# A change to a kernel

A Trainium2 kernel in raw Bass. Each change is traced through the code before it is run; then its result is given, and at the end why.

## The inputs

From the reference program:

~~~python
D_MODEL = 2048
BATCH = 1
SEQ = 256
DEPTH = 2
DEC_BATCH = 8
DEC_SEQ = 1
PAST_LEN = 2048
PAGE_SIZE = 128
MIX_WIDTH = D_MODEL
N_MEM = 256
MEM_HEADS = 4
MEM_HEAD_DIM = 128
MEM_WIDTH = MEM_HEADS * MEM_HEAD_DIM
TOK_WIDTH = MIX_WIDTH - MEM_WIDTH
FOX_HEAD_DIM = 128
FOX_HEADS = TOK_WIDTH // FOX_HEAD_DIM
RWKV_HEAD_DIM = 64
RWKV_HEADS = TOK_WIDTH // RWKV_HEAD_DIM
DECAY_LORA = 96
ICLR_LORA = 96
SHIFT_DIM = 3 * TOK_WIDTH + DECAY_LORA + ICLR_LORA
FOX_IN = 3 * TOK_WIDTH + FOX_HEADS + MEM_WIDTH + MIX_WIDTH
RWKV_IN = SHIFT_DIM + MEM_WIDTH + MIX_WIDTH
FOX_SPLITS = (TOK_WIDTH, 2 * TOK_WIDTH, 3 * TOK_WIDTH, 3 * TOK_WIDTH + FOX_HEADS, 3 * TOK_WIDTH + FOX_HEADS + MEM_WIDTH)
RWKV_SPLITS = (SHIFT_DIM, SHIFT_DIM + MEM_WIDTH)
SHIFT_SPLITS = (TOK_WIDTH, 2 * TOK_WIDTH, 3 * TOK_WIDTH, 3 * TOK_WIDTH + DECAY_LORA)
N_FOX_LAYERS = (DEPTH + 1) // 2
N_RWKV_LAYERS = DEPTH // 2
Q_BLOCK = 128
RMS_EPS = 1e-6
GN_EPS = 64e-5
NEG_INF = -1e30
~~~

The reference program's inputs, by name, type and shape:

~~~text
x_prompt: float32 [1, 256, 2048]
x_sample: float32 [8, 1, 2048]
cache_fox_k: float32 [1, 160, 128, 12, 128]
cache_fox_v: float32 [1, 160, 128, 12, 128]
cache_fox_logf: float32 [1, 160, 128, 12]
cache_mem_k: float32 [2, 8, 256, 4, 128]
cache_mem_v: float32 [2, 8, 256, 4, 128]
state_rwkv_wkv: float32 [1, 8, 24, 64, 64]
state_rwkv_shift: float32 [1, 8, 1, 4800]
page_table: int32 [8, 16]
mem_prompt: float32 [1, 256, 2048]
g_pre: float32 [2, 2048]
g_post: float32 [2, 2048]
g_mem: float32 [2, 2048]
w_mem: float32 [2, 2048, 1024]
w_o: float32 [2, 2048, 2048]
fox_w_in: float32 [1, 2048, 7180]
fox_b_f: float32 [1, 12]
rwkv_w_in: float32 [1, 2048, 7360]
rwkv_mu: float32 [1, 4800]
rwkv_w0: float32 [1, 1536]
rwkv_w_w2: float32 [1, 96, 1536]
rwkv_a0: float32 [1, 1536]
rwkv_w_a2: float32 [1, 96, 1536]
rwkv_k_k: float32 [1, 1536]
rwkv_k_a: float32 [1, 1536]
rwkv_r_k: float32 [1, 1536]
rwkv_ln_w: float32 [1, 1536]
rwkv_ln_b: float32 [1, 1536]
~~~

## The kernel

This version passes the check below. Parts that the changes do not touch are left out, as marked.

~~~python
from contextlib import ExitStack
import numpy as np
import concourse.bass as bass
from concourse import mybir
F32 = mybir.dt.float32
I32 = mybir.dt.int32
ALU = mybir.AluOpType
ACT = mybir.ActivationFunctionType
AX = mybir.AxisListType
P = 128
D = 2048
KT = D // P
# ... lines 13 to 189 left out
def trunk_step(nc, I, O):
    ctx = ExitStack()
    with ctx:
# ... lines 193 to 195 left out
        def sem(name):
            if name not in sems:
                sems[name] = ctx.enter_context(nc.semaphore(name))
            return sems[name]
# ... lines 200 to 231 left out
        psum = ctx.enter_context(nc.psum_tensor("psum", [P, 8, 512], F32))
# ... lines 233 to 253 left out
        S = r0.take(2, PAGES * FH)
# ... lines 255 to 437 left out
        def _(sp):
# ... lines 439 to 451 left out
            for u, (name, index, kind, first) in enumerate(UNITS):
# ... lines 453 to 474 left out
                if (kind, first) == ("wo", 2):
                    sp.wait_ge(sem("u_out"), 1)
# ... lines 477 to 592 left out
        def _(pe):
# ... lines 594 to 596 left out
                if t == 0:
                    pe.wait_ge(*unit_full(u))
                w = unit_at(u).rearrange("p (k n) -> p k n", k=KT)
                bank = m + 4 if 2 <= m < 4 else m % 2
                if bank < 2:
                    pe.wait_ge(sem("p_free"), m + 1)
                for k in range(KT):
                    last = mm(psum[:, bank, 0:n], w[:, k, t * P:(t + 1) * P], rhs[:, k, 0:n], start=(k == 0), stop=(k == KT - 1))
                last.then_inc(sem("p_done"), 1)
            def half_tile(m, half, rhs, n):
                u, t = m // 2, m % 2
                if half == 0:
                    if t == 0:
                        pe.wait_ge(*unit_full(u))
                    pe.wait_ge(sem("p_free"), m + 1)
                w = unit_at(u).rearrange("p (k n) -> p k n", k=KT)
                for k in range(8 * half, 8 * half + 8):
                    last = mm(psum[:, m % 2, 0:n], w[:, k, t * P:(t + 1) * P], rhs[:, k, 0:n], start=(k == 0), stop=(k == KT - 1))
                if half:
                    last.then_inc(sem("p_done"), 1)
            def first_tiles():
                for c in range(4):
                    pe.wait_ge(sem(f"proj_in{c}"), 16)
                    pe.wait_ge(sem("h_out"), c + 1)
                    for t in range(2):
                        w = wring[:, 0, :].rearrange("p (k n) -> p k n", k=KT)
                        for k in range(4 * c, 4 * c + 4):
                            last = mm(psum[:, t, 0:T], w[:, k, t * P:(t + 1) * P], hT[:, k, :], start=(k == 0), stop=(k == KT - 1))
                        if c == 3:
                            last.then_inc(sem("p_done"), 1)
            def lora_tiles():
                pe.wait_ge(sem("proj_in2"), 48)
                pe.wait_ge(sem("y_out"), 2 * FEW0)
                for k in range(KT):
                    pe.wait_ge(sem("h_out"), 8 + k + 1)
                    for t in range(2):
                        w = wring[:, 0, t * KT * LORA:(t + 1) * KT * LORA].rearrange("p (k n) -> p k n", k=KT)
                        last = mm(psum[0:LORA, 6 + t, 0:T], w[:, k, :], hT[:, k, :], start=(k == 0), stop=(k == KT - 1))
                        if k == KT - 1:
                            last.then_inc(sem("p_done"), 1)
                    if k == KT - 3:
                        for n, (out, total) in enumerate(((B, accg), (Wp, accx), (Xp, accxx))):
                            pe.wait_ge(sem("n_acc"), min(n + 4, 5))
                            mm(out[:, 0:T], ones, total, start=True, stop=True).then_inc(sem("n_ss"), 1)
            def memory_queries():
                for t in range(4):
                    m, slot = M_QM1 + t, 1 - t // 2
                    if t % 2 == 0:
                        pe.wait_ge(sem(f"proj_in{2 + slot}"), (64, 32)[slot])
                    w = wring[:, slot, :].rearrange("p (k n) -> p k n", k=KT)
                    pe.wait_ge(sem("p_free"), m + 1 if t >= 2 else M_LORA + 2)
                    for k in range(KT):
                        last = mm(psum[:, m % 2, 0:T], w[:, k, t % 2 * P:(t % 2 + 1) * P], hT[:, k, :], start=(k == 0), stop=(k == KT - 1))
                        if t == 3 and k in (3, 7, 11):
                            last.then_inc(sem("q_read"), 1)
                    last.then_inc(sem("p_done"), 1)
            def late_part(part):
                m, quarter = M_G1 + part // 4, part % 4
                v, t = part // 8, m % 2
                if quarter == 0:
                    if t == 0:
                        pe.wait_ge(*late_full(v))
                    pe.wait_ge(sem("p_free"), m + 1)
                w = gunit[:, v % 3, :].rearrange("p (k n) -> p k n", k=KT)
                for k in range(4 * quarter, 4 * quarter + 4):
                    last = mm(psum[:, m % 2, 0:T], w[:, k, t * P:(t + 1) * P], hT[:, k, :],
                              start=(k == 0), stop=(k == KT - 1))
                if quarter == 3:
                    last.then_inc(sem("p_done"), 1)
            def few_products(i):
                layer, v = FEW[i]
                a11, a12, a21, a22 = few_weights(i)
                b11, b12, b21, b22 = few_inputs()
                s1, s2, s3, s4 = (wsum[:, i % 2, n, :, :] for n in range(4))
                t1, t2, t3, t4 = (tsum[:, n, :, :] for n in range(4))
                pe.wait_ge(*few_full(i))
                if i >= 2:
                    pe.wait_ge(sem("y_out"), 2 * (i - 1))
                def product(q, w, x):
                    for k in range(KT // 2):
# ... lines 677 to 683 stand in the diff
                product(Q5, s1, t1)
                if i == FEW0:
                    pe.wait_ge(sem("u_out"), 5)
                product(Q2, a12, b21)
                pe.wait_ge(sem("t_sum"), 4 * layer + 2)
                pe.wait_ge(sem("w_sum"), 4 * i + 3)
                product(Q6, s2, t2).then_inc(sem("few_y"), 1)
                pe.wait_ge(sem("t_sum"), 4 * layer + 3)
                product(Q4, a22, t4)
                pe.wait_ge(sem("t_sum"), 4 * layer + 4)
                product(Q7, s3, t3).then_inc(sem("few_y"), 1)
                pe.wait_ge(sem("w_sum"), 4 * i + 4)
                product(Q3, s4, b22).then_inc(sem("p_done"), 2)
            def scores(o, keys, queries, causal):
                pe.wait_ge(sem("at_e"), o)
                for t in range(NT):
                    nk = P * (t + 1) if causal else NMEM
                    out = Xp[:, t * NPR:t * NPR + nk]
                    last = mm(out, queries[:, t * P:(t + 1) * P], keys[:, 0:nk], start=True, stop=not causal)
                    if causal:
                        h = o - MH
                        last = mm(out, ident[:, h:h + 1].to_broadcast([P, P]), dT[:, 0:nk], start=False, stop=True)
                last.then_inc(sem("at_s"), 1)
            def turn_weights(o, causal, Pw):
                pe.wait_ge(sem("at_p"), o + 1)
                pe.wait_ge(sem("at_pt"), o)
                for t in range(NT):
                    for kt_ in range(t + 1 if causal else NT):
                        last = nc.tensor.transpose(B[:, kt_ * NPR + t * P:kt_ * NPR + (t + 1) * P],
                                                   Pw[:, t, kt_ * P:(kt_ + 1) * P], ident)
                last.then_inc(sem("at_t"), 1)
            def weigh(o, values, causal, PTw):
                pe.wait_ge(sem("at_pt"), o + 1)
                pe.wait_ge(sem("at_o"), o)
                if causal:
                    mm(Y[:, 0:P], values[:, 0, :], PTw[:, 0, 0:P], start=True, stop=True)
                q0 = P if causal else 0
                mm(Y[:, q0:NPR], values[:, 0, :], PTw[:, 0, q0:NPR], start=True, stop=False)
                mm(Y[:, q0:NPR], values[:, 1, :], PTw[:, 1, q0:NPR], start=False, stop=True).then_inc(sem("at_y"), 1)
            def forget(n):
                if n == 0:
                    pe.wait_ge(sem("wf_in"), 16)
                    for k in range(KT):
                        if k % 4 == 0:
                            pe.wait_ge(sem("h_out"), 4 + k // 4 + 1)
                        last = mm(Y[0:FH, 0:T], wfb[:, k, :], hT[:, k, :], start=(k == 0), stop=(k == KT - 1))
                    last.then_inc(sem("f_mm"), 1)
                elif n == 1:
                    pe.wait_ge(sem("f_vec"), 2)
                    for t in range(NT):
                        last = nc.tensor.transpose(B[:, t * FH:(t + 1) * FH], fpT[:, t * P:(t + 1) * P], ident[0:FH, 0:FH])
                    last.then_inc(sem("f_mm"), 1)
                else:
                    pe.wait_ge(sem("f_act"), 3)
                    mm(Y[0:FH, 0:P], frow[:, 0, :], cst[:, C_TRI:C_TRI + P], start=True, stop=False)
                    mm(Y[0:FH, 0:P], frow[:, 1, :], ones, start=False, stop=True)
                    mm(Y[0:FH, P:2 * P], frow[:, 1, :], cst[:, C_TRI:C_TRI + P], start=True, stop=True).then_inc(sem("f_mm"), 1)
            def forget_rates(n):
                if n == 0:
                    pe.wait_ge(sem("pt_in"), 48)
                    pe.wait_ge(sem("qb_c"), WP_LF[0])
                    for h in range(FH):
                        last = mm((Wp, Xp, Vp)[h // 4][:, h % 4 * P:(h % 4 + 1) * P], LF[:, h:PAGE_W:FH], cst[:, C_REV:C_REV + P],
                                  start=True, stop=True)
                    last.then_inc(sem("lf_t"), 1)
                elif n == 2:
                    pe.wait_ge(sem("lf_fs"), 1)
                    for c in (1, 2, 0):
                        if c == 0:
                            pe.wait_ge(sem("qb_c"), WP_LF[1])
                        out, cols = (Wp, Xp, Vp)[c], slice(c * 512, (c + 1) * 512)
                        mm(out, cst[:, C_TRI:C_TRI + P], lfT[:, cols], start=True, stop=False)
                        mm(out, ones, Fs[:, cols], start=False, stop=True).then_inc(sem("d_t"), 1)
            def memory_sums():
                pe.wait_ge(sem("n_sq"), 2)
                mm(A[:, 0:NMEM], ones, oT[:, 0, 0:NMEM], start=True, stop=True).then_inc(sem("n_ss"), 1)
            def memory_rows(layer, h):
                pe.wait_ge(sem("p_free"), M_OF[f"m{layer}", MH + h] + 1 + 2)
                pe.wait_ge(sem(B_FREE["mr", layer, h][0]), B_FREE["mr", layer, h][1])
                for t in range(NT):
# ... lines 764 to 861 left out
                mm(A[:, 256:256 + nh], ones, ps[:, 0:nh], start=True, stop=True).then_inc(sem("sm_den"), 1)
# ... lines 863 to 911 left out
                    mm(A[:, 256:288], ones, ps1, start=True, stop=True).then_inc(sem("sm_den"), 1)
# ... lines 913 to 978 left out
            pe.wait_ge(sem("u_out"), 1)
# ... lines 980 to 1226 left out
        def _(act):
# ... lines 1228 to 1442 left out
            act.wait_ge(sem("u_out"), 1)
# ... lines 1444 to 1594 left out
            act.wait_ge(sem("u_out"), 5)
# ... lines 1596 to 1611 left out
        def _(dve):
# ... lines 1613 to 1731 left out
                                                       ALU.mult, ALU.add, S[:, n % 2, j * FH + h:j * FH + h + 1])
                    if k < FIRST:
                        last = first_scores(k, 2)
                last.then_inc(sem("k_used"), 1)
            def over_pages(n, buf):
                if STREAMS[n] == MS:
                    return buf.rearrange("p (t c) -> p c t", t=2)
                return buf.rearrange("p (g h) -> p h g", h=FH)
            def largest(n):
                dve.wait_ge(sem("k_used"), KST[n + 1])
                if STREAMS[n] == MS:
                    v_.tensor_reduce(mx[:, 0:32], SM.rearrange("p t c -> p c t"), AX.X, ALU.max).then_inc(sem("sm_mx"), 1)
                    return
                x, nw = STREAMS[n], PAGES * FH
                dve.wait_ge(sem("lf_d"), 3)
                ch.do(tt(S[:, n % 2, :], S[:, n % 2, :], DS[:, x * nw:(x + 1) * nw], ALU.add))
                v_.tensor_reduce(mx[:, 0:FH], over_pages(n, S[:, n % 2, :]), AX.X, ALU.max).then_inc(sem("sm_mx"), 1)
            def spread_largest(n):
                nh = 32 if STREAMS[n] == MS else FH
                dve.wait_ge(sem("sm_mt"), n + 1)
                ch.do(v_.tensor_reduce(m12[0:nh, :], A[0:nh, 0:P], AX.X, ALU.max))
                ts(dg[0:nh, 0:nh], ident[0:nh, 0:nh], m12[0:nh, 0:1], None, ALU.mult).then_inc(sem("sm_dg"), 1)
            def less_largest(n):
                dve.wait_ge(sem("sm_mb"), n + 1)
                if STREAMS[n] == MS:
                    tt(SM, SM, A[:, 256:288].unsqueeze(1).to_broadcast([P, 2, 32]), ALU.subtract).then_inc(sem("sm_sub"), 1)
                    return
                mb = A[:, 256:256 + FH]
                v_.tensor_copy(M1[:, :, STREAMS[n]:STREAMS[n] + 1].rearrange("p h a -> p (h a)"), mb)
                s3 = S[:, n % 2, :].rearrange("p (g h) -> p g h", h=FH)
                tt(s3, s3, mb.unsqueeze(1).to_broadcast([P, PAGES, FH]), ALU.subtract).then_inc(sem("sm_sub"), 1)
            def sums(n):
                dve.wait_ge(sem("sm_e"), n + 1)
                if STREAMS[n] == MS:
                    v_.tensor_reduce(ps[:, 0:32], PM[:, 0:64].rearrange("p (t c) -> p c t", t=2), AX.X, ALU.add).then_inc(sem("sm_ps"), 1)
                    return
                v_.tensor_reduce(ps[:, 0:FH], over_pages(n, Ps[:, n % 2, 0:PAGES * FH]), AX.X, ALU.add).then_inc(sem("sm_ps"), 1)
            def denominators(n):
                dve.wait_ge(sem("sm_den"), n + 1)
                if STREAMS[n] == MS:
                    v_.reciprocal(rdenM.rearrange("p m h -> p (m h)"), A[:, 256:288]).then_inc(sem("sm_done"), 1)
                else:
                    v_.tensor_copy(D1[:, :, STREAMS[n]:STREAMS[n] + 1].rearrange("p h a -> p (h a)"),
                                   A[:, 256:256 + FH]).then_inc(sem("sm_done"), 1)
            def merge():
                dve.wait_ge(sem("self_out"), 1)
                dve.wait_ge(sem("sm_done"), N_STREAMS - 1)
                ch.do(tt(mf, M1, fS, ALU.add))
                ch.do(tt(mall, mf, selfS, ALU.max))
                tt(e1, mf, mall, ALU.subtract)
                tt(e2, selfS, mall, ALU.subtract).then_inc(sem("mg_in"), 1)
                dve.wait_ge(sem("ov_c"), V_COPIES[-1])
                dve.wait_ge(sem("mg_e"), 1)
                tt(den, D1, e1, ALU.mult)
                ch.do(tt(num, o1, e1, ALU.mult))
                ch.do(tt(e1, vS, e2, ALU.mult))
                tt(den, den, e2, ALU.add)
                ch.do(tt(num, num, e1, ALU.add))
                ch.do(v_.reciprocal(den, den))
                ch.do(tt(oT[:, 0:FH, NPR:T], num, den, ALU.mult))
                dve.wait_ge(sem("gp_out"), 4)
                tt(gT[:, 0:FH, NPR:T], oT[:, 0:FH, NPR:T], gT[:, 0:FH, NPR:T], ALU.mult)
            def memory_outputs():
                dve.wait_ge(sem("sm_done"), N_STREAMS)
                dve.wait_ge(sem("ov_c"), V_COPIES[-1] + 4)
                ch.do(tt(oT[:, FH:KT, NPR:T], o1M.rearrange("p m h -> p h m"), rdenM.rearrange("p m h -> p h m"), ALU.mult))
            def memory_samples():
                n = N_STREAMS
                v_.memset(PM1[:, 64:96], 0.0)
                for j in range(NS):
                    dve.wait_ge(sem(f"k_full{j % 4}"), 16 * (K_FILLS + 4))
                    dve.wait_ge(sem("qb_c"), CST[-1] + j + 1)
                    for t in range(2):
                        for h in range(MH):
                            page = kpg[:, j, t * 512 + h * P:t * 512 + (h + 1) * P]
                            last = v_.tensor_tensor_reduce(page, page, qb1[:, j % 3, h * P:(h + 1) * P], 1.0, 0.0,
                                                           ALU.mult, ALU.add, SM1[:, t, 4 * j + h:4 * j + h + 1])
                    last.then_inc(sem("k_used"), 1)
                dve.wait_ge(sem("k_used"), NK + NS)
                v_.tensor_reduce(mx1, SM1.rearrange("p t c -> p c t"), AX.X, ALU.max).then_inc(sem("sm_mx"), 1)
# ... lines 1812 to 1823 stand in the diff
                rows4 = slice(4 * c, 4 * c + 4)
                dve.wait_ge(sem("p_free"), M_G1 + G1_ROWS[c] + 1 + 2)
                split = min(max(G1_KEPT, rows4.start), rows4.stop)
                for src, a, b in ((sg, rows4.start, split), (gT, split, rows4.stop)):
                    if a < b:
                        last = tt(gT[:, a:b, :], oT[:, a:b, :], src[:, a:b, :], ALU.mult)
                last.then_inc(sem("u_out"), 1)
            def input_sums(layer, part):
                b11, b12, b21, b22 = few_inputs()
                t1, t2, t3, t4 = (tsum[:, n, :, :] for n in range(4))
                done = lambda n: dve.wait_ge(sem("t_sum"), 4 * layer + n)
                if part == 0:
                    tt(t1, b12, b11, ALU.subtract).then_inc(sem("t_sum"), 1)
                    return
                done(1)
                tt(t2, b22, t1, ALU.subtract).then_inc(sem("t_sum"), 1)
                done(2)
                tt(t4, b21, t2, ALU.subtract).then_inc(sem("t_sum"), 1)
                tt(t3, b22, b12, ALU.subtract).then_inc(sem("t_sum"), 1)
            def weight_sums(i):
                layer, v = FEW[i]
                a11, a12, a21, a22 = few_weights(i)
                s1, s2, s3, s4 = (wsum[:, i % 2, n, :, :] for n in range(4))
                dve.wait_ge(*few_full(i))
                if layer == 0 or v >= 2:
                    dve.wait_ge(sem("p_done"), (M_WO0, M_WO1)[layer] + 2 * (v - 1))
                tt(s1, a21, a22, ALU.add).then_inc(sem("w_sum"), 1)
                tt(s3, a11, a21, ALU.subtract).then_inc(sem("w_sum"), 1)
                dve.wait_ge(sem("w_sum"), 4 * i + 1)
                tt(s2, s1, a11, ALU.subtract).then_inc(sem("w_sum"), 1)
                dve.wait_ge(sem("w_sum"), 4 * i + 3)
                tt(s4, a12, s2, ALU.subtract).then_inc(sem("w_sum"), 1)
            def joined(i):
                layer, v = FEW[i]
                y0, y1 = oT[:, 2 * v, :], oT[:, 2 * v + 1, :]
                q = lambda n: few_bank(i, n)
                dve.wait_ge(sem("few_y"), 2 * i + 1)
                ch.do(v_.tensor_copy(u1, q(Q1)))
                ch.do(tt(u2, u1, q(Q6), ALU.add))
                tt(y0[:, 0:TH], u1, q(Q2), ALU.add)
                dve.wait_ge(sem("few_y"), 2 * i + 2)
                ch.do(tt(u3, u2, q(Q7), ALU.add))
                tt(y1[:, 0:TH], u3, q(Q4), ALU.add)
                tt(y1[:, TH:T], u3, q(Q5), ALU.add).then_inc(sem("y_out"), 1)
                ch.do(tt(u4, u2, q(Q5), ALU.add))
                dve.wait_ge(sem("p_done"), (M_WO0, M_WO1)[layer] + 2 * v + 2)
                tt(y0[:, TH:T], u4, q(Q3), ALU.add).then_inc(sem("y_out"), 1)
            def few_units(layer):
                first = PLAIN0 if layer == 0 else 0
                for v in range(first, 8):
                    i = FEW.index((layer, v))
                    if v < 7:
                        weight_sums(i + 1)
                    for j in (2 * v - 2, 2 * v - 1) if v else ():
                        output_sums(layer, j)
                    joined(i)
                for j in () if layer else (14,):
                    output_sums(layer, j)
            def squares_of_x():
                for n in range(16):
                    x = xT[:, n, :]
                    if n == 0:
                        ch.do(tt(accxx, x, x, ALU.mult))
                    else:
                        ch.do(tt(prx, x, x, ALU.mult))
                        last = tt(accxx, accxx, prx, ALU.add)
                        if n == 15:
                            last.then_inc(sem("n_acc"), 1)
                        else:
                            ch.do(last)
            def output_sums(layer, j):
                nth, n = 16 * layer + j, TILES[layer][j]
                dve.wait_ge(sem("p_free"), (M_WO0, M_WO1)[layer] + j + 1 + 2)
                s, total = (sq0, sq1)[layer][:, j % 2, :], (acc0, acc1)[layer]
                if layer or j < 14:
                    last = v_.tensor_copy(total, s) if j == 0 else tt(total, total, s, ALU.add)
                if layer:
                    last.then_inc(sem("sq_used"), 1)
                    dve.wait_ge(sem("sq_used"), nth + 1)
                    if j == 13:
# ... lines 1904 to 1979 left out
            tt(gT[:, FH:KT, NPR:T], oT[:, FH:KT, NPR:T], gT[:, FH:KT, NPR:T], ALU.mult).then_inc(sem("u_out"), 1)
            dve.wait_ge(sem("u_out"), 1)
# ... lines 1982 to 2117 left out
                    tt(Ub, unit16, Nb, ALU.subtract)
                    tt(Tb, unit16, Nb.rearrange("p i t -> p t i"), ALU.subtract).then_inc(sem("fs_out"), 1)
                def diagonals():
                    dve.wait_ge(sem("fs"), FS * (o + 1))
                    on = masks[:, K_BM:K_BM + P].rearrange("p (b t) -> p b t", b=8).unsqueeze(1).to_broadcast([P, 8, 8, BLK])
                    tt(TU.rearrange("p q (u b t) -> p (q u) b t", u=2, b=8),
                       TUc.rearrange("p q u t -> p (q u) t").unsqueeze(2).to_broadcast([P, 8, 8, BLK]), on, ALU.mult)\
                        .then_inc(sem("tu16"), 1)
                def centred():
                    dve.wait_ge(sem("gn_y"), 2 * (o - 1) + 1)
                    stt(yT, Y[:, 0:T], -1.0 / 64, yT, ALU.mult, ALU.add).then_inc(sem("gn_in"), 1)
                def variances():
                    dve.wait_ge(sem("gn_y"), 2 * (o - 1) + 2)
                    ts(grn, Y[:, 0:T], 1.0 / 64, GN_EPS, ALU.mult, ALU.add).then_inc(sem("gn_ms"), 1)
                def normed():
                    dve.wait_ge(sem("gn_rt"), o)
                    ch.do(v_.reciprocal(grn, grn))
                    ch.do(stt(yT, yT, lnv[:, o - 1, 0:1], grn, ALU.mult, ALU.mult))
                    stt(oT[:, o - 1, :], yT, lnv[:, o - 1, 1:2], oT[:, o - 1, :], ALU.add, ALU.add).then_inc(sem("pair_done"), 1)
                if prepare and not solve:
                    dve.wait_ge(sem("at_o"), 2 * MH + FH)
                    v_.memset(WS, 0.0)
                    v_.memset(NM, 0.0).then_inc(sem("nm_zero"), 1)
                if prepare:
                    mix()
                    keys()
                if solve:
                    diagonals()
                if late and not prepare:
                    centred()
                if prepare:
                    decays()
                if late:
                    variances()
                if prepare:
                    normal_keys()
                    scaled()
                if solve:
                    level(0)
                if late:
                    normed()
                if prepare:
                    matrix(0)
                    matrix(1)
                if solve:
                    level(1)
                if prepare:
                    matrix(2)
                    matrix(3)
                    tt(zt, s3, bs(kk), ALU.mult).then_inc(sem("z_in"), 1)
                    ch.do(tt(s3, s3, bs(lw), ALU.mult))
                    dve.wait_ge(sem("z_y"), o + 2)
                    ch.do(tt(zt, x3(A), bs(bb), ALU.mult))
                    ch.do(tt(s3, s3, zt, ALU.subtract))
                    dve.wait_ge(sem("vb"), 64 * (o + 2))
                    ch.do(tt(zt, x3(Z[:, 1, :]), bs(km), ALU.mult))
                    tt(rh, r[:, NPR:T].unsqueeze(2).to_broadcast([P, NS, 2]),
                       blockones[:, 0:P:64].unsqueeze(1).to_broadcast([P, NS, 2]), ALU.mult)
                    tt(s3, s3, zt, ALU.add).then_inc(sem("ss_out"), 1)
                    blocks()
                    dve.wait_ge(sem("ys_y"), o + 2)
                    own_head = B[:, 0:2 * NS].rearrange("p (n c) -> p n c", c=4)
                    for h in range(2):
                        for t in range(2):
                            last = v_.tensor_copy(ys[64 * h:64 * h + 64, a, t:NS:2], own_head[64 * t:64 * t + 64, :, 2 * t + h])
                    last.then_inc(sem("prepared"), 1)
                else:
                    scaled_state()
                if solve:
                    dve.wait_ge(sem("y_y"), 2 * o + 2)
                    v_.tensor_copy(yT[:, 0:P], Y[:, P:2 * P])
                    v_.tensor_copy(yT[:, P:NPR], Wp[:, P:2 * P])
                    v_.tensor_copy(yT[:, NPR:T], ys[:, b, :]).then_inc(sem("gn_in"), 1)
                    dve.wait_ge(sem("pair_stored_p"), 16 * o)
                    dve.wait_ge(sem("st_in"), o + 1)
                    ch.do(tt(ST, S0p, Xp[:, 256 + P:512], ALU.add))
                    stt(ST, ST, sc4[:, b, 3:4], blockones, ALU.mult, ALU.mult).then_inc(sem("st_out"), 1)
            dve.wait_ge(sem("masks_in"), 16)
            for o in range(-1, RP + 1):
                turn_of(o)
# ... lines 2198 to 2206 stand in the diff
            gated(3)
            dve.wait_ge(sem("u_out"), 5)
            input_sums(1, 1)
            few_units(1)
            dve.wait_ge(sem("p_free"), M_WO1 + 16 + 2)
            dve.wait_ge(sem("n_rt"), 5)
            ch.do(v_.reciprocal(rs1, rs1))
            for k0, k1, on_pe in ADDED:
                if on_pe:
                    tt(oT[:, k0:k1, :], oT[:, k0:k1, :], rs1.unsqueeze(1).to_broadcast([P, k1 - k0, T]), ALU.mult)\
                        .then_inc(sem("y_normed"), 1)
                else:
                    residual(k0, k1, rs1).then_inc(sem("x_out"), 1)
_OUTS = {"yT": (P, KT * T), "mk": (2, P, MH * NMEM), "mv": (2, P, MH * NMEM), "fk": (P, FH * T), "fv": (P, FH * T),
         "lf": (FH, T), "sh": (P, SHT * 9), "wp": (RP, P, P), "ws": (RP, P, NS * 64)}
def kernel(**inputs):
    import concourse.bacc as bacc
    from concourse.bass_utils import run_bass_kernel_spmd as run
    x = {k: np.asarray(v) for k, v in inputs.items()}
    def tiles(a):
        return a.reshape(-1, P, a.shape[1]).transpose(1, 0, 2)
    def units(w, cols=U):
        n = w.shape[1] // cols
        return w.reshape(KT, P, n, cols).transpose(2, 1, 0, 3).reshape(n, P, KT * cols)
    def columns(a):
        return a.reshape(-1, P).T
    A_ = {}
    A_["consts"], A_["masks"] = shape_constants()
    A_["xT"] = tiles(np.concatenate([x["x_prompt"][0], x["x_sample"][:, 0]], 0).T)
    A_["memT"] = tiles(x["mem_prompt"][0].T)
    A_["gvec"] = np.concatenate([columns(x[n][l]) for n in ("g_pre", "g_post", "g_mem") for l in range(2)], 1)
    A_["bf"] = x["fox_b_f"][0][:, None]
    w = x["fox_w_in"][0]
    tw = FH * P
    A_["wq"] = units(w[:, :tw])
    A_["wkv"] = np.stack([units(w[:, tw:2 * tw]), units(w[:, 2 * tw:3 * tw])], 1).reshape(12, P, KT * U)
    A_["wf"] = tiles(w[:, 3 * tw:3 * tw + FH])
    at = 3 * tw + FH
    A_["wqm0"] = units(w[:, at:at + MH * P])
    A_["wg0"] = units(w[:, at + MH * P:])
    for l in range(2):
        A_[f"wo{l}"] = units(x["w_o"][l])
        A_[f"wm{l}"] = units(x["w_mem"][l])
    w = x["rwkv_w_in"][0]
    at = 3 * tw + 2 * LORA
    A_["wl"] = units(w[:, 3 * tw:at], LORA)
    A_["wqm1"] = units(w[:, at:at + MH * P])
    A_["wg1"] = units(w[:, at + MH * P:])
    mu, sh = x["rwkv_mu"][0], x["state_rwkv_shift"][0][:, 0]
    rkv = w[:, :3 * tw].reshape(KT, P, 3, RP, P).transpose(3, 1, 0, 2, 4).reshape(RP, P, KT * RW)
    def lora(a):
        a = a.reshape(LORA, RP, P).transpose(1, 0, 2)
        return np.concatenate([a, np.zeros((RP, P - LORA, P), np.float32)], 1)
    vecs = [mu[:tw], mu[tw:2 * tw], mu[2 * tw:3 * tw]] + [x[n][0] for n in (
        "rwkv_w0", "rwkv_a0", "rwkv_k_k", "rwkv_k_a", "rwkv_r_k")]
    vecs = np.stack(vecs, 1).reshape(RP, P, 8)
    A_["lnv"] = np.stack([x[n][0] for n in ("rwkv_ln_w", "rwkv_ln_b")], 1).reshape(RP, P, 2).transpose(1, 0, 2).reshape(P, RP * 2)
    shift = sh[:, :3 * tw].reshape(NS, 3, RP, P).transpose(2, 3, 1, 0).reshape(RP, P, 3 * NS)
    A_["wrkv"] = rkv
    A_["vrkv"] = np.concatenate([lora(x["rwkv_w_w2"][0]), lora(x["rwkv_w_a2"][0]), vecs, shift], 2)
    def padded(a):
        return np.concatenate([a, np.zeros((P - LORA,) + a.shape[1:], np.float32)], 0)
    A_["muL"] = padded(mu[3 * tw:].reshape(2, LORA).T)
    A_["shL"] = padded(sh[:, 3 * tw:].reshape(NS, 2, LORA).transpose(2, 1, 0))
    A_["s0"] = x["state_rwkv_wkv"][0].reshape(NS, RP, 2, 64, 64).transpose(1, 2, 4, 0, 3).reshape(RP, P, NS * 64)
    A_["ck"] = x["cache_fox_k"][0].reshape(-1, P, PAGE_W)
    A_["cv"] = x["cache_fox_v"][0].reshape(-1, P, PAGE_W)
    A_["cf"] = x["cache_fox_logf"][0]
    A_["cmk"] = x["cache_mem_k"].reshape(2 * NS, NMEM, MH * P)
    A_["cmv"] = x["cache_mem_v"].reshape(2 * NS, NMEM, MH * P)
    A_["pt"] = x["page_table"].reshape(-1)
    nc = bacc.Bacc("TRN2", target_bir_lowering=False, num_devices=1)
    arrays, I, O = {}, {}, {}
    for n, a in A_.items():
        a = np.ascontiguousarray(a)
        arrays["in_" + n] = a
        I[n] = nc.dram_tensor("in_" + n, a.shape, mybir.dt.from_np(a.dtype), kind="ExternalInput").ap()
    for n, shape in _OUTS.items():
        O[n] = nc.dram_tensor("out_" + n, shape, F32, kind="ExternalOutput").ap()
    trunk_step(nc, I, O)
# ... lines 2287 to 2303 left out
~~~

## The check

Each version is built for the chip and then run in the instruction-level simulator with its race detector on. The run must end, and the outputs must be finite and agree with the reference within bounds. A version can fail by a data race, a semaphore race, a deadlock, NaN or inf, wrong values, a read of memory that it has not written, or a refusal by the build. The simulator fills memory that was never written with NaN and refuses most reads of bytes that still belong to an earlier tile.

## Change 1, to the kernel above

~~~diff
--- before.py
+++ after.py
@@ -677,7 +677,7 @@
                         last = mm(few_bank(i, q), w[:, k, :], x[:, k, :], start=(k == 0), stop=(k == KT // 2 - 1))
                     return last
                 if i == FEW0:
-                    pe.wait_ge(sem("u_out"), 3)
+                    pe.wait_ge(sem("u_out"), 4)
                 product(Q1, a11, b11)
                 pe.wait_ge(sem("t_sum"), 4 * layer + 1)
                 pe.wait_ge(sem("w_sum"), 4 * i + 1)
@@ -1812,12 +1812,15 @@
                 dve.wait_ge(sem("sm_mt"), n + 1)
                 ch.do(v_.tensor_reduce(m121[0:32, :], A[0:32, 0:P], AX.X, ALU.max))
                 ts(dg1[0:32, :], ident[0:32, 0:32], m121[0:32, 0:1], None, ALU.mult).then_inc(sem("sm_dg"), 1)
+                gated(0)
                 dve.wait_ge(sem("sm_mb"), n + 1)
                 tt(SM1, SM1, A[:, 256:288].unsqueeze(1).to_broadcast([P, 2, 32]), ALU.subtract).then_inc(sem("sm_sub"), 1)
                 dve.wait_ge(sem("sm_e"), n + 1)
                 v_.tensor_reduce(ps1, PM1[:, 0:64].rearrange("p (t c) -> p c t", t=2), AX.X, ALU.add).then_inc(sem("sm_ps"), 1)
+                gated(1)
                 dve.wait_ge(sem("sm_den"), n + 1)
                 ch.do(v_.reciprocal(rden1.rearrange("p m h -> p (m h)"), A[:, 256:288]))
+                gated(2)
                 dve.wait_ge(sem("ov_c"), OV_COPIES + 4)
                 ch.do(tt(oT[:, FH:KT, NPR:T], o11.rearrange("p m h -> p h m"), rden1.rearrange("p m h -> p h m"), ALU.mult))
             def gated(c):
@@ -2198,9 +2201,6 @@
             dve.wait_ge(sem("pair_done"), RP)
             memory_samples()
             weight_sums(FEW0)
-            gated(0)
-            gated(1)
-            gated(2)
             dve.wait_ge(sem("u_out"), 3)
             dve.wait_ge(sem("p_done"), M_WO1)
             input_sums(1, 0)
~~~

### Trace

1. The diff, hunk by hunk.
   - `few_products`, at `i == FEW0`: the wait on `u_out` before `product(Q1, a11, b11)` goes from 3 to 4. It guards the operands in SBUF and the PSUM bank `few_bank(i, Q1)`.
   - `memory_samples`: `gated(0)` goes after the `dg1` write, `gated(1)` after the `ps1` reduce and `gated(2)` after the `rden1` reciprocal. Between them they touch `oT`, `gT`, `sg`, `p_free` and `u_out`.
   - The main Vector sequence: the three calls after `weight_sums(FEW0)` go. `gated(3)` stays later.

2. The `u_out` counts. The line on `gT[:, FH:KT, NPR:T]` increments to 1. `gated(0)` gives 2, `gated(1)` gives 3, `gated(2)` gives 4 and `gated(3)` gives 5. The order of the calls is unchanged, and the increments printed are all on Vector. The waits for 1 and 5 keep their meaning. Vector's wait for 3 before `input_sums(1, 0)` is now met when 4 is already there; it still covers `gated(0)` and `gated(1)`.

3. Do the moved products read or write anything that the memory samples use? `rows4` is 0:4, 4:8 and 8:12 for c = 0, 1, 2. FH = 1536 / 128 = 12. The sample result goes to `oT[:, FH:KT, NPR:T]`, rows 12 to 15. The rows are disjoint. The inputs `oT[:, 0:12]` come from `normed()`, which increments `pair_done`; `dve.wait_ge(sem("pair_done"), RP)` stands before `memory_samples()`. So every row is final before `gated(0)`.

4. Operands are legal: each product has SBUF tensors over all 128 partitions, starting at partition 0. The two inputs therefore share a quadrant, and the hang that the Trainium skill describes for two inputs in different quadrants does not arise.

5. Neighbours on Vector. `dg1` is written before `gated(0)` and signalled through `sm_dg`; `gated(0)` does not read it. `ps1` goes through `sm_ps`. The reciprocal is inside `ch.do`, and its reader `rden1` comes after `gated(2)` and the `ov_c` wait. No fresh result is consumed by the next instruction without an order.

6. Can the moved waits close a cycle? `gated(0)` waits for `p_free` at `M_G1 + G1_ROWS[0] + 1 + 2`. Vector has already issued `sm_dg`, but `sm_sub` waits behind the gate. A cycle needs Scalar or Tensor to wait on `sm_sub`, or on a later signal of Vector, before the gate tile for rows 0 to 3 is freed. `late_part` itself waits only on `late_full` and on `p_free`, for the two-bank rotation, so a gate tile has no wait on the sample softmax of its own. Its place in the Tensor queue and the Scalar copies are in lines left out. The same holds for `gated(1)` and `gated(2)` against the signals that Vector raises behind each of them. No printed line shows a cycle.

7. Does the wait for 4 hold up what `gated(2)` needs? `gated(2)` follows `sm_den`, raised by the product `mm(A[:, 256:288], ones, ps1, ...)`. If `few_products(FEW0)` stood before that product in the Tensor queue, the passing code would already hang, since its wait for 3 lay behind the whole of `memory_samples`. So the new wait does not hold up that product.

8. What did the old wait for 3 imply besides rows 0 to 7? It implied that Vector was past all of `memory_samples`, including its reads of `A[:, 256:288]`. With the new order 3 would come before the reciprocal reads `A`. The value 4 comes after it, because `ch.do` orders the reciprocal before `gated(2)`. So the change from 3 to 4 keeps Tensor off bank `A` while Vector reads it.

9. An implication is lost: the old value came after `ov_c` reached `OV_COPIES + 4`; 4 now comes before that wait. Could `product(Q1, ...)` write a bank from which the sample outputs are still being copied? The later products are safe: `Q5` waits for `w_sum` at `4 * i + 1`, raised in `weight_sums(FEW0)`, which Vector reaches after the `ov_c` wait. Only `Q1` is exposed. The mapping `few_bank` and the banks of the sample outputs are in lines left out, as is any wait ahead of it on Tensor. A shared bank would be a collision by the Trainium skill's PSUM page; nothing printed shows that sharing.

10. `b11` for `Q1` and `t1` use rows from `gated(0)` and `gated(1)`. `Q2` still waits for 5, so rows 12 to 15 are complete before they are read.

11. Weighing: counts, rows and operands close. The riskiest new access is the `Q1` write, guarded by `pe.wait_ge(sem("u_out"), 4)`, which covers the reads of `A` but not the output copies. A bank race there and a queue cycle through `p_free` remain possible only through unprinted lines. The forecast is that the version passes.

Verdict before the run: it passes the check (chance of passing: 74 in 100).

### Result

The version passed the check. It also gave the right result on a Trainium2 chip.

## Why change 1 passed

A near version failed with a data race:

~~~text
PsumBankConflict: PSUM bank conflict (core 0): PE WRITE(psum) and the earlier DVE READ(psum) both use PSUM bank 2, partitions 0-31, and nothing orders them: the earlier instruction is DVE instruction #4888 and engine PE is only synchronized with DVE instructions through #4887.
Prior Instruction I-17257 : DVE Reciprocal wait:S[sm_den]>=10 out=[dt.float32@arena_set+4225:[[11930, 128], [1, 32]]] in=[dt.float32@psum_set+1280:[[4096, 128], [1, 32]]]  update:S[dve_step]++1
[cut]
~~~

From that version to this one:

~~~diff
--- before.py
+++ after.py
@@ -678,5 +678,5 @@
                     return last
                 if i == FEW0:
-                    pe.wait_ge(sem("u_out"), 3)
+                    pe.wait_ge(sem("u_out"), 4)
                 product(Q1, a11, b11)
                 pe.wait_ge(sem("t_sum"), 4 * layer + 1)
~~~

The easiest place to break is the Tensor wait before `product(Q1, a11, b11)` at `i == FEW0`. In the original order all of `memory_samples()` came before `gated(1)`, so `u_out` at 3 also showed that Vector had finished reading `A[:, 256:288]`. The move puts `gated(1)` ahead of the `rden1` reciprocal, so 3 no longer shows that. `gated(2)` stands after that reciprocal, which `ch.do` wraps, so `pe.wait_ge(sem("u_out"), 4)` restores the order.

The near version kept 3. Its message names a DVE Reciprocal waiting for `sm_den` >= 10 that reads 32 columns at PSUM element 1280. That is bank 2, columns 256 to 287, which fits `A[:, 256:288]`. Tensor was synchronised only through #4887, the instruction before reciprocal #4888. The PE write is not named; it is likely the first product of `Q1`.

The deciding rule comes from the message: two engines on one PSUM bank and the same partitions must be ordered. The Trainium skill's PSUM page states it too, per bank and 32-partition quadrant. The pass and the correct chip result agree with it.

The trace in hindsight. The forecast was right. Step 8 decided it: it saw that 3 would precede the reciprocal's reads of `A` and that 4 follows them, which is the pair on whose Vector side the near version failed. Step 6 rested on left-out lines for the Tensor queue and the gate copies, step 8 on the unprinted `ch.do`, step 9 on the unprinted `few_bank`, and step 10 on the unprinted `few_inputs`. The message shows that the reciprocal carries `update:S[dve_step]++1`, which fits step 8's reading of `ch.do`. The clean run settles the doubts of steps 6 and 9 for this build: no deadlock and no bank conflict with the output copies was reported.

To carry over. When a semaphore's increments are moved earlier among other work on the same engine, list what each wait on its counts also implied, PSUM reads included, and check that the new count still comes after the last such read of a bank that the waiting engine writes next, unless something else orders the two.
